# A change to a kernel

A Trainium2 kernel in raw Bass. Each change is traced through the code before it is run; then its result is given, and at the end why.

## The inputs

From the reference program:

~~~python
D_MODEL = 1024
BATCH = 1
SEQ = 512
DEPTH = 1
D_CONV = D_MODEL
CONV_A_WIDTH = 31
D_RNN = 1536
N_RNN_HEADS = 16
RNN_HEAD_DIM = D_RNN // N_RNN_HEADS
CONV_B_WIDTH = 4
LRU_C = 8.0
D_FF = 4 * D_MODEL
EPS = 1e-6
SPLITS = (D_CONV, D_CONV, D_RNN, D_RNN, D_MODEL, D_MODEL)
D_IN = sum(SPLITS)
DEPTH_2 = 2
N_A_LAYERS = DEPTH_2 // 2
N_B_LAYERS = DEPTH_2 - N_A_LAYERS
HGRN_EXPAND = 128
HGRN_HEADS = D_MODEL // HGRN_EXPAND
HGRN_DK = HGRN_EXPAND
HGRN_DV = D_MODEL // HGRN_HEADS
HGRN_CHUNK = 64
MLA_HEADS = 16
MLA_NOPE = 128
MLA_ROPE = 64
MLA_V = 128
MLA_Q_LORA = 256
MLA_KV_LORA = 256
ROPE_THETA = 10000.0
QBLOCK = 128
D_FF_2 = 4 * D_MODEL
_drawn_inputs = setup_inputs
def setup_inputs(seed=0):
    out = dict(first_inputs(seed))
    for name, value in second_inputs(seed + 1).items():
        if name != "x":
            out[name + "_2"] = value
    return out
def setup_inputs(seed=0):
    import zlib
    import numpy as np
    out = dict(_drawn_inputs(seed))
    spreads = {}
    factors = {'g_mix': 4.281,
     'conv_a_b': 2.858,
     'ln_g': 5.279,
     'ln_b': 6.024,
     'b_rg_a': 8.0,
     'b_rg_x': 8.0,
     'g_mlp': 2.754,
     'hgrn_norm_2': 3.411,
     'hgrn_g_norm_2': 4.615,
     'mla_norm_2': 8.0,
     'mla_q_norm_2': 8.0,
     'kv_in_norm_2': 8.0,
     'kv_norm_2': 8.0,
     'final_norm_2': 8.806,
     'mlp_norm_2': 3.877}
    for name, (base, spread) in spreads.items():
        noise = np.random.default_rng([zlib.crc32(name.encode()), seed]).standard_normal(out[name].shape)
        drawn = base * np.exp(spread * noise) if base else spread * noise
        out[name] = __import__('jax').numpy.asarray(drawn.astype(out[name].dtype))
    for name, factor in factors.items():
        out[name] = (out[name] * factor).astype(out[name].dtype)
    return out
~~~

## The kernel

This version passes the check below. Parts that the changes do not touch are left out, as marked.

~~~python
from contextlib import ExitStack
import numpy as np
import concourse.bass as bass
from concourse import mybir
P = 128
T = 512
TB = T // P
D = 1024
KD = D // P
D_RNN = 1536
RT = D_RNN // P
TAPS_A = 31
TAPS_B = 4
HEADS_H = 8
HEADS_M = 16
NOPE, ROPE = 128, 64
LORA = 256
D_FF = 4096
Q_FF = D_FF // 4
SCALE = float(NOPE + ROPE) ** -0.5
LEVELS = (64, 32, 16, 8, 4, 2, 1)
Y_BANKS = (4, 5, 6, 0, 1, 2, 3, 4)
BO_BANKS = (6, 7, 0, 1)
EPS = 1e-6
# ... lines 25 to 27 left out
ALU = mybir.AluOpType
ACT = mybir.ActivationFunctionType
AX = mybir.AxisListType.X
VECTOR_WIDTHS = [
# ... lines 32 to 37 left out
COLUMN = {}
# ... lines 39 to 42 left out
N_COLUMNS = _at
CHUNKS = [("ug", 8), ("xb", 6), ("sb", 4), ("gb", 6), ("sa", 4), ("bandya", 8), ("bo", 8), ("wo", 4),
          ("mlp0", 32), ("hg", 16), ("hwo", 4), ("mlp1", 32), ("kvq", 4), ("att", 8), ("mwo", 8),
          ("mlp2", 32)]
FIRST = {}
# ... lines 48 to 51 left out
N_CHUNKS = _at
MASK_COLUMNS = len(LEVELS) * 64 + P
BAND = [(0, 0), (1, 0), (0, 1), (1, 1), (2, 1), (1, 2), (2, 2)]
def build_program(nc, a, out):
    ctx = ExitStack()
    with ctx:
        top = [nc.sbuf_base + (-nc.sbuf_base) % 32]
        def place(name, shape, dt, at=None):
            size = int(np.prod(shape[1:])) * (1 if dt == U8 else 4)
            where = top[0] if at is None else at
            if at is None:
                top[0] += size + (-size) % 32
            return nc.alloc_sbuf_tensor_at(name, list(shape), dt, offset=where), where
        def sem(name):
            return ctx.enter_context(nc.semaphore(name))
        raw, _ = place("raw", [P, 2, 2048], F32)
        w_hi, _ = place("w_hi", [P, 2, 2048], F32R)
        w_lo, _ = place("w_lo", [P, 2, 2048], F32R)
# ... lines 70 to 75 left out
        X, _ = place("X", [P, KD, T], F32)
        XH, a_xh = place("XH", [P, KD, T], F32R)
        XL, _ = place("XL", [P, KD, T], F32R)
        S = top[0]
        TILE = T * 4
        x_tm, _ = place("x_tm", [P, TB, D], F32, S)
        CO, _ = place("CO", [P, KD, T], F32, S)
        LR, _ = place("LR", [P, 6, T], F32, S)
        MH, _ = place("MH", [P, KD, T], F32R, S)
        V, _ = place("V", [P, RT, T], F32, S + 8 * TILE)
        VGH, _ = place("VGH", [P, RT, T], F32R, S + 8 * TILE)
        G, _ = place("G", [P, RT, T], F32, S + 20 * TILE)
        VGL, _ = place("VGL", [P, RT, T], F32R, S + 20 * TILE)
        XBR_MORE = RT * 4 * 4
        XBR, _ = place("XBR", [P, RT, 4 + T], F32, S + 20 * TILE)
        SBG, _ = place("SBG", [P, KD, T], F32, S + 32 * TILE + XBR_MORE)
        ML, _ = place("ML", [P, KD, T], F32R, S + 32 * TILE + XBR_MORE)
        GA, _ = place("GA", [P, KD, T], F32, S + 40 * TILE + XBR_MORE)
        M, _ = place("M", [P, KD, T], F32, S + 40 * TILE + XBR_MORE)
        PAD = TAPS_A - 1
        UP, _ = place("UP", [P, 2, PAD + T], F32, a_tmp + 2 * TILE)
        VH, _ = place("VH", [P, 3, T], F32R, a_tmp)
        VL, _ = place("VL", [P, 3, T], F32R, a_tmp + 3 * TILE)
        assert a_rst == a_tmp + 4 * TILE
        at_end = S + 48 * TILE + XBR_MORE
        FH, _ = place("FH", [P, KD, T], F32R, S)
        FL, _ = place("FL", [P, KD, T], F32R, S + KD * TILE)
        base = S
        OH, _ = place("OH", [P, KD, T], F32R, base)
        OL, _ = place("OL", [P, KD, T], F32R, base + 8 * TILE)
# ... lines 106 to 120 left out
        AH, _ = place("AH", [P, HEADS_M, T], F32R, a_xh)
        AL, _ = place("AL", [P, HEADS_M, T], F32R, S)
        base = S + 16 * TILE
        KN, _ = place("KN", [P, 4, T], F32, base)
        QN, _ = place("QN", [P, 4, T], F32, base + 4 * TILE)
        VT, _ = place("VT", [P, TB, 512], F32, base + 8 * TILE)
        TRIANGLE = TB * (TB + 1) // 2 * P
        PM, _ = place("PM", [P, 2, TRIANGLE], F32, base + 12 * TILE)
        PT, _ = place("PT", [P, TRIANGLE], F32, base + 17 * TILE)
        QR, _ = place("QR", [P, 4, T], F32, base + 20 * TILE)
        KR, _ = place("KR", [P, T], F32, base + 24 * TILE)
# ... lines 132 to 135 left out
        CKH, _ = place("CKH", [P, 2, T], F32R, base + 28 * TILE)
        CKL, _ = place("CKL", [P, 2, T], F32R, base + 30 * TILE)
        CQH, _ = place("CQH", [P, 2, T], F32R, a_tmp)
        CQL, _ = place("CQL", [P, 2, T], F32R, a_tmp + 2 * TILE)
        CQ, _ = place("CQ", [P, 8, T], F32, S + 8 * TILE)
        CK, _ = place("CK", [P, 8, T], F32, S)
# ... lines 142 to 146 left out
        ps = ctx.enter_context(nc.psum_tensor("ps", [P, 8, T], F32))
# ... lines 148 to 150 left out
        halves = sem("halves")
# ... lines 152 to 158 left out
        S_ = {}
        def s_(name):
            if name not in S_:
                S_[name] = sem(name)
            return S_[name]
# ... lines 164 to 171 left out
        def att(name, value):
            return s_(taken_over[name][0]), value + taken_over[name][1]
# ... lines 174 to 181 left out
        def signals(n, what):
            if kind_of[n] == "norm":
                if what in ("hi", "lo"):
                    return 0 if n == "n_fin1" else KD
                return 1 if what in ("ln", "inv") else KD
            if kind_of[n] == "scaled":
                if what in ("hi", "lo"):
                    return KD
                return 0 if n in ("n_hg", "n_mla") else {"sq": KD, "add": KD - 1, "mean": 1, "ln": 1, "inv": 1}[what]
            if kind_of[n] == "small":
                return 1 if what in ("mean", "ln", "inv") else 2
            return {"mlp": {"t": 4 + 32, "sq": 32, "fh": 32, "fl": 4 + 32, "dn": 4 + 32}, "sum": {"x": 4 + KD}}[kind_of[n]][what]
        def sig(n, what):
            return s_(kind_of[n] + "_" + what)
        def at(n, what, value):
            stages = kinds[kind_of[n]]
            return sig(n, what), value + sum(signals(m, what) for m in stages[:stages.index(n)])
        def half_at(c, j=1):
            return 2 * c + (5 + j)
        def col(name, k=0, n=1):
            return vec[:, COLUMN[name] + k:COLUMN[name] + k + n]
        def dcol(name, k):
            return vec[:, bass.ds(k + COLUMN[name], 1)]
        def w8(t, s, n):
            v = t[:, s].rearrange("p (k n) -> p k n", k=8)
            return [v[:, k, n * P:(n + 1) * P] for k in range(8)]
        def w1(t, s, kt):
            v = t[:, s, 0:kt * P].rearrange("p (k n) -> p k n", k=kt)
            return [v[:, k] for k in range(kt)]
        def rows(b):
            return slice(b * (b + 1) // 2 * P, (b + 1) * (b + 2) // 2 * P)
        def y_half(n):
            return y_tm[:, n % TB, n // TB * 512:n // TB * 512 + 512]
        class Count:
            def __init__(self, eng, name):
                self.eng, self.sem, self.at = eng, s_(name), 0
            def put(self, instruction):
                instruction.then_inc(self.sem, 1)
                self.at = self.at + 1
                return self.at
            def wait(self, value=None):
                self.eng.wait_ge(self.sem, self.at if value is None else value)
        def inverse_act(act, n, width, dst=None):
            act.activation(rst[:, 0], ps[:, 7], ACT.Ln, bias=col("eps"), scale=1.0 / width).then_inc(sig(n, "ln"), 1)
            act.wait_ge(*at(n, "ln", 1))
            act.activation(rst[:, 1] if dst is None else dst, rst[:, 0], ACT.Exp, scale=-0.5)\
                .then_inc(sig(n, "inv"), 1)
        def norm_act(act, n, ready, split=True, first=None):
            for k in range(KD):
                act.wait_ge(*ready(k))
                if k >= 4:
                    act.wait_ge(*at(n, "mean", k - 3))
# ... lines 234 to 242 left out
        def norm_pe(pe, n):
            for k in range(KD):
                pe.wait_ge(*at(n, "sq", k + 1))
                pe.matmul(ps[:, 7], ones[:], tmp[:, k % 4], start=k == 0, stop=k == KD - 1)\
                    .then_inc(sig(n, "mean"), 1)
        def norm_dve(dve, n, gain, off=0, split=True, invert=True):
            if invert:
                dve.wait_ge(*at(n, "inv", 1))
            for k in range(KD + 1):
                if k < KD:
                    if split and k >= 2:
                        dve.wait_ge(*at(n, "lo", k - 1))
                    dve.scalar_tensor_tensor(tmp[:, 2 + k % 2] if split else X[:, k], X[:, k],
                                             col(gain, off + k), rst[:, 1], ALU.mult, ALU.mult)\
                        .then_inc(sig(n, "t"), 1)
                if split and k >= 1:
                    dve.wait_ge(*at(n, "hi", k))
                    dve.tensor_tensor(XL[:, k - 1], tmp[:, 2 + (k - 1) % 2], XH[:, k - 1].bitcast(F32),
                                      ALU.subtract).then_inc(sig(n, "lo"), 1)
        def scaled_act(act, n, k, ready, gain, off=0, xh=XH):
            act.wait_ge(*ready)
            act.activation(xh[:, k], X[:, k], ACT.Copy, scale=col(gain, off + k)).then_inc(sig(n, "hi"), 1)
        def square_act(act, n, k):
            if k >= 4:
                act.wait_ge(*at(n, "add", k - 4 + (k == 4)))
            act.activation(tmp[:, k % 4], X[:, k], ACT.Square).then_inc(sig(n, "sq"), 1)
        def rest_act(act, n):
            act.wait_ge(*at(n, "mean", 1))
            inverse_act(act, n, D)
        def scaled_dve(dve, n, k, gain, off=0, xh=XH, xl=XL):
            dve.wait_ge(*at(n, "hi", k + 1))
            dve.scalar_tensor_tensor(xl[:, k], X[:, k], col(gain, off + k), xh[:, k].bitcast(F32), ALU.mult,
                                     ALU.subtract).then_inc(sig(n, "lo"), 1)
        def square_dve(dve, n, k):
            if k == 0:
                return
            dve.wait_ge(*at(n, "sq", k + 1))
            if k >= 2:
                dve.wait_ge(*at(n, "add", k - 1))
            dve.tensor_tensor(rst[:, 0], rst[:, 0] if k >= 2 else tmp[:, 0], tmp[:, k % 4], ALU.add)\
                .then_inc(sig(n, "add"), 1)
        def squares_pe(pe, n):
            pe.wait_ge(*at(n, "add", KD - 1))
            pe.matmul(ps[:, 7], ones[:], rst[:, 0], start=True, stop=True).then_inc(sig(n, "mean"), 1)
        block = ctx.enter_context(nc.Block())
        @block.sync
        def _(sp):
# ... lines 290 to 295 left out
            def slot_free(c):
                sp.wait_ge(lo_done, c + 1)
            def load8(c, s, w, col0, row0=0, waited=False):
                if not waited:
                    slot_free(c)
                v = raw[:, s].rearrange("p (k n) -> p k n", k=8)
                for h in range(2):
                    sp.dma_start(v[:, 4 * h:4 * h + 4],
                                 w[bass.ds(row0 + 512 * h, 512), bass.ds(col0, 256)]
                                 .rearrange("(k p) n -> p k n", p=P)).then_inc(raw_in[s], 16)
            def load1(c, s, w, col0, kt):
                slot_free(c)
                v = raw[:, s, 0:kt * P].rearrange("p (k n) -> p k n", k=kt)
                for h in range(2):
                    sp.dma_start(v[:, h * kt // 2:(h + 1) * kt // 2],
                                 w[h * kt * P // 2:(h + 1) * kt * P // 2, bass.ds(col0, P)]
                                 .rearrange("(k p) n -> p k n", p=P)).then_inc(raw_in[s], 16)
            w_in = a["w_in"]
            def load_pairs(stage, iters, col0):
                c = FIRST[stage]
                with sp.Fori(0, iters) as i:
                    for s in range(2):
                        load8(2 * i + c + s, s, w_in, i * 512 + 256 * s + col0)
# ... lines 319 to 361 left out
            def load_mlp(c, up, down):
                with sp.Fori(0, 4) as q:
                    with sp.Fori(0, 2) as i:
                        for s in range(2):
                            load8(8 * q + 2 * i + c + s, s, up, q * Q_FF + i * 512 + 256 * s)
                    with sp.Fori(0, 2) as i:
                        for s in range(2):
                            load8(8 * q + 2 * i + c + 4 + s, s, down, i * 512 + 256 * s, q * Q_FF)
# ... lines 370 to 418 left out
            for b, (ready, n) in enumerate((("y_act", 3), ("y_dve", 3), ("y_act", 4), ("y_dve", 4))):
                sp.wait_ge(s_(ready), n)
                sp.dma_start(out[0, b * P:(b + 1) * P], y_tm[:, b]).then_inc(out_done, 16)
            sp.wait_ge(out_done, 16 * TB)
# ... lines 423 to 425 left out
            def split_lo(c, s):
                pool.wait_ge(hi_done, c + 1)
                pool.tensor_tensor(w_lo[:, s], raw[:, s], w_hi[:, s].bitcast(F32), ALU.subtract)\
                    .then_inc(lo_done, 1)
# ... lines 430 to 440 left out
        def _(act):
            def split_hi(c, s):
                act.wait_ge(raw_in[s], 16 * (c - s) + 32)
                act.wait_ge(halves, 2 * c + 2)
                act.activation(w_hi[:, s], raw[:, s], ACT.Copy).then_inc(hi_done, 1)
            for k in range(KD):
                act.wait_ge(s_("x_turned"), k + 1)
# ... lines 448 to 454 left out
            def four_columns(stage, i, dst, func, bias, off=0):
                c = FIRST[stage]
                for j in range(4):
                    act.wait_ge(halves, half_at(2 * i + c + j // 2, j % 2))
                    act.activation(dst[:, bass.ds(4 * i + j, 1), off:off + T], ps[:, j:j + 1], func,
                                   bias=dcol("b_in", 4 * i + bias + j)).then_inc(ev, 1)
                    if j % 2:
                        split_hi(2 * i + c + j // 2 + 2, j // 2)
            def columns(stage, iters, dst, func, bias, off=0):
                with act.Fori(0, iters) as i:
                    four_columns(stage, i, dst, func, bias, off)
# ... lines 466 to 477 left out
            def gelu_act(g):
                for j in range(3):
                    if g:
                        act.wait_ge(s_("gb_g"), 3 * g - 2 + j)
                    act.wait_ge(ev, 4 + 36 + 3 * g + j + 1)
                    act.activation(ps[:, 4 + j], G[:, 3 * g + j], ACT.Square).then_inc(s_("gb_zz"), 1)
                for j in range(3):
                    act.wait_ge(s_("gb_p"), 3 * g + j + 1)
                    act.activation(ps[:, 4 + j], ps[:, 4 + j], ACT.Tanh, scale=0.7978845608028654)\
                        .then_inc(s_("gb_th"), 1)
# ... lines 488 to 557 left out
            def sum_act(st, chunks, n, gain, off=0, xh=XH):
                per = KD // chunks
                for k in range(KD):
                    if k % per == 0:
                        split_hi(FIRST[st] + k // per + 2, k // per % 2)
                    scaled_act(act, n, k, at(st, "x", k + 5), gain, off, xh)
                    square_act(act, n, k)
                rest_act(act, n)
            def mlp_act(n, after):
                c = FIRST[n]
                def up(q):
                    with act.Fori(0, 2) as i:
                        for j in range(4):
                            act.wait_ge(*at(n, "t", 8 * q + 4 * i + j + 5))
                            act.activation(FH[:, bass.ds(4 * i + j, 1)], tmp[:, j % 2:j % 2 + 1], ACT.Square)\
                                .then_inc(sig(n, "fh"), 1)
                            if j % 2:
                                split_hi(8 * q + 2 * i + c + j // 2 + 2, j // 2)
# ... lines 576 to 590 left out
            def after_mlp0(k):
                act.wait_ge(*at("mlp0", "dn", 28 + k + 1))
                act.activation(XH[:, k], X[:, k], ACT.Copy, scale=small[:, 48 + k:49 + k]).then_inc(sig("n_hg", "hi"), 1)
                if k >= 2:
                    act.wait_ge(s_("f_add"), max(2 * k - 4, 2))
                act.activation(tmp[:, k % 2], X[:, k], ACT.Square).then_inc(s_("f_sq"), 1)
                act.activation(tmp[:, 2 + k % 2], X[:, k], ACT.Square, scale=col("g_final", k)).then_inc(s_("f_sq"), 1)
# ... lines 598 to 607 left out
            def gates_act(h, before=True):
                act.wait_ge(s_("h_q0"), h + 1)
                act.activation(HSG[:, 0], HZ[:], ACT.Sigmoid).then_inc(s_("hq_sg"), 1)
                act.wait_ge(s_("h_f0"), h + 1)
                act.activation(HF[:], HF[:], ACT.Sigmoid).then_inc(s_("hf_sg"), 1)
                split_hi(2 * h + c + 2, 0)
            def out_gate_act(h, n):
                act.wait_ge(s_("h_g0"), h + 1)
                act.activation(HSG[:, 1], HGATE[:, n], ACT.Sigmoid).then_inc(s_("hg_sg"), 1)
            def decays_act(h, n):
                act.wait_ge(s_("hf_done"), h + 1)
                act.activation(HF[:], HF[:], ACT.Ln).then_inc(s_("h_ln"), 1)
                act.wait_ge(s_("h_scan"), h + 1)
                act.activation(HEB[:, n], HF[:], ACT.Exp).then_inc(s_("h_eb"), 1)
                act.wait_ge(s_("h_kd_arg"), h + 1)
                act.activation(HKD[:, n], HKD[:, n], ACT.Exp).then_inc(s_("h_kd_e"), 1)
                for l in range(len(LEVELS)):
                    act.wait_ge(s_("h_arg"), 14 * h + 2 * l + 2)
                    act.activation(HE[:, l], HE[:, l], ACT.Exp).then_inc(s_("h_e"), 1)
                split_hi(2 * h + c + 3, 1)
            def values_act(h, n):
                act.wait_ge(s_("h_vt"), h + 1)
                act.activation(HV[:, n].rearrange("p b v -> p (b v)"), ps[:, 3], ACT.Copy).then_inc(s_("h_v"), 1)
# ... lines 631 to 662 left out
            def after_mlp1(k):
                scaled_act(act, "n_mla", k, at("mlp1", "dn", 28 + k + 1), "mla_norm_2")
                square_act(act, "n_kv", k)
# ... lines 666 to 672 left out
            def small_squares(n, W):
                for k in range(2):
                    act.wait_ge(*at(n, "c", k + 1))
                    act.activation(W[:, 4 + k], W[:, k], ACT.Square).then_inc(sig(n, "sq"), 1)
            def small_rest(n, W, hi):
                act.wait_ge(*at(n, "mean", 1))
                inverse_act(act, n, LORA, W[:, 6])
                for k in range(2):
                    act.wait_ge(*at(n, "t", k + 1))
                    act.activation(hi[:, k], W[:, 2 + k], ACT.Copy).then_inc(sig(n, "hi"), 1)
# ... lines 683 to 691 left out
            with act.Fori(0, 4) as i:
# ... lines 693 to 706 left out
                def exps(h):
                    for b in range(TB):
                        act.wait_ge(*att("a_nmax", 16 * i + 4 * h + b + 1))
                        act.wait_ge(*att("a_pt", 16 * i + 4 * h + b + 1))
                        act.activation(PM[:, h % 2, rows(b)], ps[:, b, 0:(b + 1) * P], ACT.Exp,
                                       bias=small[:, 100 + b:101 + b], scale=SCALE,
                                       accum_out=small[:, 104 + b:105 + b]).then_inc(att("a_exp", 0)[0], 1)
                def turned(h):
                    for b in range(TB):
                        act.wait_ge(*att("a_pt", 16 * i + 4 * h + b + 9))
                        act.wait_ge(*att("a_pv", 4 * i + h + 1))
                        act.activation(PT[:, rows(b)], ps[:, 4 + b % 2, 0:(b + 1) * P], ACT.Copy).then_inc(att("a_ptc", 0)[0], 1)
                def out_hi(h):
                    act.wait_ge(*att("a_pv", 4 * i + h + 2))
                    act.activation(AH[:, bass.ds(4 * i + h, 1)], ps[:, 6:7], ACT.Copy).then_inc(att("ah_done", 0)[0], 1)
# ... lines 722 to 728 left out
            def after_mlp2(k):
                act.wait_ge(*at("mlp2", "dn", 28 + k + 1))
                if k >= 4:
                    act.wait_ge(s_("y_add"), max(k - 4, 1))
                act.activation(tmp[:, k % 4], X[:, k], ACT.Square).then_inc(s_("y_sq"), 1)
                act.activation(X[:, k], X[:, k], ACT.Copy, scale=col("final_norm_2", k)).then_inc(s_("y_gain"), 1)
# ... lines 735 to 746 left out
        def _(dve):
# ... lines 748 to 777 left out
            dve.tensor_scalar(e, ch, 2.0, None, ALU.mult).then_inc(s_("ch_done"), 1)
            dve.wait_ge(*at("n_mix", "lo", KD))
            dve.memset(UP[:, :, 0:PAD], 0.0).then_inc(s_("pads"), 1)
            dve.wait_ge(s_("pads"), 2)
# ... lines 782 to 810 left out
            for i in range(3):
                for k in range(TAPS_B):
                    for j in range(4):
# ... lines 814 to 824 left out
                        else:
                            dve.wait_ge(part, 12 * i + 4 * (k - 1) + j + 1)
                            dve.scalar_tensor_tensor(dst, src, w, acc, ALU.mult, ALU.add)\
                                .then_inc(part if k < TAPS_B - 1 else s_("v_done"), 1)
            dve.wait_ge(s_("v_done"), RT)
            conv_a(3)
# ... lines 831 to 865 left out
            def gate_input(i):
                for j in range(3):
                    dve.tensor_scalar(VH[:, j:j + 1], V[:, bass.ds(3 * i + j, 1)], 1.0, None, ALU.mult).then_inc(s_("vh_done"), 1)
                for j in range(3):
                    dve.wait_ge(s_("vh_done"), 3 * i + j + 1)
                    dve.tensor_tensor(VL[:, j:j + 1], V[:, bass.ds(3 * i + j, 1)], VH[:, j:j + 1].bitcast(F32),
                                      ALU.subtract).then_inc(s_("vl_done"), 1)
# ... lines 873 to 876 left out
            for k in range(KD):
                dve.wait_ge(s_("uh_done"), k + 1)
                dve.tensor_tensor(XL[:, k], CO[:, k], XH[:, k].bitcast(F32), ALU.subtract).then_inc(s_("ul_done"), 1)
            def group(i, last=False):
                tiles = [(j, bass.ds(3 * i + j, 1), 3 * i + j + 1) for j in range(3)]
                dve.wait_ge(halves, half_at(2 * i + c))
# ... lines 883 to 934 left out
            def residual(n, c, per, banks_free, m, after):
# ... lines 936 to 938 left out
                for k in range(KD):
                    dve.wait_ge(halves, half_at(c + k // 2, k % 2) if per == 2 else half_at(c + k))
                    dve.tensor_tensor(X[:, k], X[:, k], ps[:, k % 4], ALU.add).then_inc(xs, 1)
                    if k:
# ... lines 943 to 947 left out
            def mlp_dve(n, after):
                c = FIRST[n]
                def up(q):
                    with dve.Fori(0, 2) as i:
                        for j in range(4):
                            f = 8 * q + 4 * i + j
                            t, t2 = tmp[:, j % 2:j % 2 + 1], tmp[:, 2 + j % 2:3 + j % 2]
                            dve.wait_ge(halves, half_at(8 * q + 2 * i + c + j // 2, j % 2))
                            dve.wait_ge(*at(n, "fl", f + 3))
                            dve.scalar_tensor_tensor(t, ps[:, j:j + 1], 0.0, rst[:, 1:2], ALU.max, ALU.mult)\
                                .then_inc(sig(n, "t"), 1)
                            dve.wait_ge(*at(n, "t", f + 5))
                            dve.tensor_tensor(t2, t, t, ALU.mult).then_inc(sig(n, "sq"), 1)
                            dve.wait_ge(*at(n, "sq", f + 1))
                            dve.wait_ge(*at(n, "fh", f + 1))
                            dve.tensor_tensor(FL[:, bass.ds(4 * i + j, 1)], t2, FH[:, bass.ds(4 * i + j, 1)].bitcast(F32),
                                              ALU.subtract).then_inc(sig(n, "fl"), 1)
# ... lines 965 to 977 left out
                after(KD - 1)
            def sum_scaled(st, per, banks_free, n, gain, off=0, xh=XH, xl=XL):
                m = n[2:]
                dve.sem_inc(sig(m, "fl"), 4)
                dve.sem_inc(sig(m, "t"), 4)
                def after(k):
                    scaled_dve(dve, n, k, gain, off, xh, xl)
                    square_dve(dve, n, k)
                residual(st, FIRST[st], per, banks_free, m, after)
                dve.wait_ge(*at(n, "inv", 1))
# ... lines 988 to 992 left out
            def after_mlp0(k):
                dve.wait_ge(*at("n_hg", "hi", k + 1))
                dve.scalar_tensor_tensor(XL[:, k], X[:, k], small[:, 48 + k:49 + k], XH[:, k].bitcast(F32), ALU.mult,
                                         ALU.subtract).then_inc(sig("n_hg", "lo"), 1)
                if k == 0:
                    return
                for n, acc in enumerate((HZ, HF)):
                    dve.wait_ge(s_("f_sq"), 2 * k + n + 1)
                    if k >= 2:
                        dve.wait_ge(s_("f_add"), 2 * (k - 2) + n + 1)
                    dve.tensor_tensor(acc[:], acc[:] if k >= 2 else tmp[:, 2 * n], tmp[:, 2 * n + k % 2], ALU.add)\
                        .then_inc(s_("f_add"), 1)
            dve.wait_ge(s_("f_gain"), 1)
            mlp_dve("mlp0", after_mlp0)
            dve.memset(HP[:], 0.0).then_inc(s_("h_ready"), 1)
            dve.wait_ge(consts_in, 32 + 32)
# ... lines 1009 to 1028 left out
            def gates_dve(h):
                dve.wait_ge(halves, half_at(2 * h + c, 1))
                dve.tensor_tensor(HZ[:], ps[:, 0], HR[:], ALU.mult).then_inc(s_("h_q0"), 1)
                dve.tensor_tensor(HF[:], ps[:, 1], HR[:], ALU.mult).then_inc(s_("h_f0"), 1)
            def levels_dve(h):
                for l in range(len(LEVELS) + 1):
# ... lines 1035 to 1038 left out
                    if l == 0:
                        dve.copy_predicated(HP[:], masks[:, 7 * 256:9 * 256], ps[:, 6]).then_inc(s_("h_g_free"), 1)
                    else:
                        m = LEVELS[l - 1]
                        dve.copy_predicated(
# ... lines 1044 to 1046 left out
            def decays_dve(h, n):
# ... lines 1048 to 1061 left out
                b4 = b.rearrange("p (c t) -> p c t", t=P)
                last = b4[:, :, P - 1:P].to_broadcast([P, TB, P])
                dve.tensor_tensor(HKD[:, n].rearrange("p (c t) -> p c t", t=P), last, b4, ALU.subtract)\
                    .then_inc(s_("h_kd_arg"), 1)
                for l, m in enumerate(LEVELS):
                    bv = b.rearrange("p (g u t) -> p g u t", u=2, t=m)
                    ev = HE[:, l].rearrange("p (g u t) -> p g u t", u=2, t=m)
# ... lines 1069 to 1071 left out
            def rest_dve(h, n):
                dve.wait_ge(halves, half_at(2 * h + c + 1, 1))
                dve.tensor_tensor(HVF[:], ps[:, 3], HR[:], ALU.mult).then_inc(s_("h_vf"), 1)
                dve.tensor_tensor(HGATE[:, n], ps[:, 2], HR[:], ALU.mult).then_inc(s_("h_g0"), 1)
            def decayed_dve(h, n):
# ... lines 1077 to 1080 left out
                dve.tensor_tensor(HKD[:, n], HKD[:, n], HK[:], ALU.mult).then_inc(s_("h_kd"), 1)
                for l, m in enumerate(LEVELS):
                    ev = HE[:, l].rearrange("p (g u t) -> p g u t", u=2, t=m)
                    qv = HQ[:].rearrange("p (g u t) -> p g u t", u=2, t=m)
# ... lines 1085 to 1088 left out
            def head_dve(h, n, more=True):
# ... lines 1090 to 1098 left out
                for b_ in range(3):
                    st = ps[:, 7, b_ * P:(b_ + 1) * P]
                    if b_ == 0:
                        dve.tensor_copy(HS[:, 0], st).then_inc(s_("h_s"), 1)
                    else:
                        dve.wait_ge(s_("h_s"), 3 * h + b_)
                        dve.scalar_tensor_tensor(HS[:, b_], HS[:, b_ - 1], HEB[:, n, b_ * P + P - 1:b_ * P + P], st,
# ... lines 1106 to 1131 left out
            def after_mlp1(k):
                scaled_dve(dve, "n_mla", k, "mla_norm_2")
                square_dve(dve, "n_kv", k)
            mlp_dve("mlp1", after_mlp1)
            for k in range(KD):
                scaled_dve(dve, "n_kv", k, "kv_in_norm_2", 0, XH2, XL2)
            dve.wait_ge(*at("n_kv", "inv", 1))
            c = FIRST["kvq"]
            def small_copy(n, W, bank, ready):
                for k in range(2):
                    dve.wait_ge(halves, ready[k])
                    dve.tensor_tensor(W[:, k], ps[:, bank + k], rst[:, 1], ALU.mult).then_inc(sig(n, "c"), 1)
            def small_norm_dve(n, W, gain, hi, lo):
                dve.wait_ge(*at(n, "inv", 1))
                for k in range(2):
                    dve.scalar_tensor_tensor(W[:, 2 + k], W[:, k], col(gain, k), W[:, 6], ALU.mult, ALU.mult)\
                        .then_inc(sig(n, "t"), 1)
                for k in range(2):
                    dve.wait_ge(*at(n, "hi", k + 1))
                    dve.tensor_tensor(lo[:, k], W[:, 2 + k], hi[:, k].bitcast(F32), ALU.subtract).then_inc(sig(n, "lo"), 1)
            small_copy("cq", CQ, 4, [half_at(c), half_at(c + 1)])
            small_copy("ckv", CK, 0, [half_at(c + 2, 0), half_at(c + 2, 1)])
# ... lines 1154 to 1165 left out
            small_norm_dve("ckv", CK, "kv_norm_2", CKH, CKL)
            dve.wait_ge(*at("ckv", "lo", 2))
            dve.wait_ge(*at("cq", "lo", 2))
            dve.sem_inc(att("al_done", 0)[0], 1)
            with dve.Fori(0, 4) as i:
# ... lines 1171 to 1178 left out
                def row_max(h):
                    for b in range(TB):
                        t = 16 * i + 4 * h + b
                        dg = ps[:, b, b * P:(b + 1) * P]
                        dve.wait_ge(*att("a_qk", t + 1))
                        dve.tensor_tensor(dg, dg, neg_t[:], ALU.add).then_inc(att("a_mask", 0)[0], 1)
                        dve.wait_ge(*att("a_mask", t + 1))
                        dve.tensor_reduce(small[:, 96 + b:97 + b], ps[:, b, 0:(b + 1) * P], AX, ALU.max)\
                            .then_inc(att("a_max", 0)[0], 1)
                        dve.wait_ge(*att("a_max", t + 1))
                        dve.tensor_scalar(small[:, 100 + b:101 + b], small[:, 96 + b:97 + b], -SCALE, None, ALU.mult)\
                            .then_inc(att("a_nmax", 0)[0], 1)
                def scale_rows(h):
                    for b in range(TB):
                        t = 16 * i + 4 * h + b
                        dve.wait_ge(*att("a_exp", t + 5))
                        dve.reciprocal(small[:, 108 + b:109 + b], small[:, 104 + b:105 + b]).then_inc(att("a_rs", 0)[0], 1)
                        dve.wait_ge(*att("a_rs", t + 1))
                        dve.tensor_scalar(PM[:, h % 2, rows(b)], PM[:, h % 2, rows(b)], small[:, 108 + b:109 + b], None,
                                          ALU.mult).then_inc(att("a_pm", 0)[0], 1)
# ... lines 1199 to 1208 left out
            def after_mlp2(k):
                if k == 0:
                    return
                dve.wait_ge(s_("y_sq"), k + 1)
                if k >= 2:
                    dve.wait_ge(s_("y_add"), k - 1)
                dve.tensor_tensor(rst[:, 0], rst[:, 0] if k >= 2 else tmp[:, 0], tmp[:, k % 4], ALU.add)\
                    .then_inc(s_("y_add"), 1)
            mlp_dve("mlp2", after_mlp2)
            dve.wait_ge(s_("y_inv"), 2)
            for n in range(1, 2 * TB, 2):
# ... lines 1220 to 1223 left out
        def _(pe):
            pe.sem_inc(halves, 4)
            pe.wait_ge(ident_in, 16)
            for k in range(KD):
# ... lines 1228 to 1232 left out
                mm.then_inc(s_("x_turned"), 1)
            def product(dst, his, los, xh, xl, start=True, stop=True):
                n = len(his)
                for k in range(n):
                    pe.matmul(dst, his[k], xh[k], start=start and k == 0, stop=False)
                    pe.matmul(dst, his[k], xl[k], start=False, stop=False)
                    mm = pe.matmul(dst, los[k], xh[k], start=False, stop=stop and k == n - 1)
                return mm
            def product_x(dst, his, los, xh, xl, start=True, stop=True):
                n = len(his)
                for k in range(n):
                    pe.matmul(dst, xh[k], his[k], start=start and k == 0, stop=False)
                    pe.matmul(dst, xh[k], los[k], start=False, stop=False)
                    mm = pe.matmul(dst, xl[k], his[k], start=False, stop=stop and k == n - 1)
                return mm
            def tiles(t, n=KD, first=0):
                return [t[:, first + k] for k in range(n)]
            def chunk_in(c):
                pe.wait_ge(lo_done, c + 3)
            def half8(s, n, bank, xh, xl):
                product(ps[:, bank], w8(w_hi, s, n), w8(w_lo, s, n), tiles(xh), tiles(xl)).then_inc(halves, 1)
            def pair(s, bank, xh, xl, ready=None):
                h = [w8(w_hi, s, n) for n in range(2)]
                l = [w8(w_lo, s, n) for n in range(2)]
                for k in range(KD):
                    if ready is not None:
                        pe.wait_ge(*ready(k))
                    for n in range(2):
                        dst = ps[:, bank + n]
                        pe.matmul(dst, h[n][k], xh[:, k], start=k == 0, stop=False)
                        pe.matmul(dst, h[n][k], xl[:, k], start=False, stop=False)
                        mm = pe.matmul(dst, l[n][k], xh[:, k], start=False, stop=k == KD - 1)
                        if k == KD - 1:
                            mm.then_inc(halves, 1)
            pe.wait_ge(consts_in, 32)
            norm_pe(pe, "n_mix")
            def plain(c, iters, ev, xh, xl, ready=None):
                with pe.Fori(0, iters) as i:
                    for j in range(2):
                        chunk_in(2 * i + c + j)
                        pe.wait_ge(*ev(4 * i + 2 * j + 2))
                        if j == 0 and ready is not None:
                            pair(0, 0, xh, xl, ready)
                        else:
                            half8(j, 0, 2 * j, xh, xl)
                            half8(j, 1, 2 * j + 1, xh, xl)
            def z_bank(first):
                return lambda v: (s_("z_evac"), v + first)
            plain(FIRST["ug"], 4, z_bank(0), XH, XL, lambda k: at("n_mix", "lo", k + 1))
            plain(FIRST["xb"], 3, z_bank(16), XH, XL)
            plain(FIRST["sb"], 2, z_bank(28), XH, XL)
# ... lines 1284 to 1289 left out
            for i in range(2):
                for j in range(2):
                    chunk_in(2 * i + c + j)
                    pe.wait_ge(s_("z_evac"), 48 + 4 * i + 2 * j + 2)
                    half8(j, 0, 2 * j, XH, XL)
                    half8(j, 1, 2 * j + 1, XH, XL)
                if i == 0:
                    pe.wait_ge(s_("xc_add"), KD - 1)
                    pe.matmul(ps[:, 7], ones[:], rst[:, 0], start=True, stop=True).then_inc(s_("var_mm"), 1)
            c = FIRST["bandya"]
            pe.wait_ge(s_("ln_inv"), 1)
            pe.wait_ge(s_("z_evac"), 4 + 56)
            pe.wait_ge(s_("gb_g"), RT)
            def band_ya(i, banks_free=None):
                chunk_in(2 * i + c)
                pe.wait_ge(s_("vl_done"), 3 * i + 3)
                if banks_free is not None:
                    pe.wait_ge(*banks_free)
                for gate in range(2):
                    for o in range(3):
                        ks = [n for n, (r, q) in enumerate(BAND) if q == o]
                        wt = [[t[:, 0, (7 * gate + n) * P:(7 * gate + n + 1) * P] for n in ks] for t in (w_hi, w_lo)]
                        mm = product(ps[:, 3 * gate + o], wt[0], wt[1],
                                     [VH[:, BAND[n][0]] for n in ks], [VL[:, BAND[n][0]] for n in ks])
                    mm.then_inc(halves, 1)
                chunk_in(2 * i + c + 1)
                pe.wait_ge(s_("ma_done"), 2 * i + 2)
                pair(1, 6, XH, XL, lambda k: (s_("ul_done"), k + 1))
            band_ya(0)
            with pe.Fori(1, 4) as i:
                band_ya(i, (s_("lru_r"), 3 * i))
            def single(c, kt, ev, xh, xl, banks=(0, 1, 2, 3), ready=None):
                with pe.Fori(0, 2) as i:
                    for j in range(4):
                        chunk_in(4 * i + c + j)
                        pe.wait_ge(*ev(4 * i + j + 1))
                        h, l = w1(w_hi, j % 2, kt), w1(w_lo, j % 2, kt)
                        for k in range(kt):
                            if ready is not None and j == 0:
                                pe.wait_ge(*ready(k))
                            mm = product(ps[:, banks[j]], [h[k]], [l[k]], [xh[:, k]], [xl[:, k]],
                                         start=k == 0, stop=k == kt - 1)
                            if k in (kt // 2 - 1, kt - 1):
                                mm.then_inc(halves, 1)
            pe.wait_ge(s_("ma_done"), 2 + KD)
            single(FIRST["bo"], RT, lambda v: (s_("yb_evac"), v), VGH, VGL, BO_BANKS, lambda k: (s_("vg_lo"), k + 1))
            plain(FIRST["wo"], 2, lambda v: at("wo", "x", v), MH, ML, lambda k: (s_("ml_done"), k + 1))
            def mlp_pe(n, xh, xl):
                c = FIRST[n]
                def up(q, i, first=False):
                    for j in range(2):
                        chunk_in(8 * q + 2 * i + c + j)
                        pe.wait_ge(*at(n, "dn", 8 * q + 2 * j + 2))
                        pe.wait_ge(*at(n, "t", 8 * q + 4 * i + 2 * j + 2))
                        if first and j == 0:
                            pair(0, 0, xh, xl, lambda k: at("n_" + n, "lo", k + 1))
                            squares_pe(pe, "n_" + n)
                        else:
                            half8(j, 0, 2 * j, xh, xl)
                            half8(j, 1, 2 * j + 1, xh, xl)
                def down(q):
                    with pe.Fori(0, 2) as i:
                        for j in range(2):
                            chunk_in(8 * q + 2 * i + c + 4 + j)
                            if j:
                                pe.wait_ge(*at(n, "t", 8 * q + 12))
                            pe.wait_ge(*at(n, "dn", 8 * q + 4 * i + 2 * j + 2))
                            if j == 0:
                                pe.wait_ge(*at(n, "t", 8 * q + 10))
                                pair(0, 0, FH, FL, lambda k: at(n, "fl", 8 * q + 5 + k))
                            else:
                                half8(1, 0, 2, FH, FL)
                                half8(1, 1, 3, FH, FL)
                up(0, 0, first=True)
                up(0, 1)
                down(0)
                with pe.Fori(1, 4) as q:
                    with pe.Fori(0, 2) as i:
                        up(q, i)
                    down(q)
            mlp_pe("mlp0", XH, XL)
            c = FIRST["hg"]
            def gates_pe(h):
                chunk_in(2 * h + c)
                pair(0, 0, XH, XL, lambda k: at("n_hg", "lo", k + 1))
            def rest_pe(h):
                chunk_in(2 * h + c + 1)
                pair(1, 2, XH, XL)
            def turn_values(h):
                pe.wait_ge(s_("h_vf"), h + 1)
                for b in range(TB):
                    mm = pe.transpose(ps[:, 3, b * P:(b + 1) * P], HVF[:, b * P:(b + 1) * P], ident[:])
                mm.then_inc(s_("h_vt"), 1)
            def head_pe(h, n, more=True):
                if more:
                    pe.wait_ge(s_("h_q0"), h + 1)
                    pe.wait_ge(s_("h_f0"), h + 1)
                    gates_pe(h + 1)
                pe.wait_ge(s_("h_t1"), h + 1)
                pe.wait_ge(s_("h_qk"), 14 * h + 14)
                for b in range(TB):
                    t = slice(b * P, (b + 1) * P)
                    mm = pe.matmul(ps[:, 6, t], HK[:, t], HQ[:, t], start=True, stop=True)
                mm.then_inc(s_("h_g"), 1)
                for l, m in enumerate(LEVELS):
                    if l >= 2:
                        pe.wait_ge(s_("h_g_free"), 8 * h + l)
# ... lines 1397 to 1418 left out
                for b in range(TB):
                    t = slice(b * P, (b + 1) * P)
                    mm = pe.matmul(ps[:, 6, t], HV[:, n, b], HP[:, t], start=True, stop=b == 0)
                    if b:
# ... lines 1423 to 1427 left out
                pe.matmul(ps[:, 7], ones[:], tmp[:, 0], start=True, stop=True).then_inc(s_("h_mean"), 1)
            pe.wait_ge(*at("mlp0", "dn", 34))
            gates_pe(0)
            pe.wait_ge(s_("f_add"), 2 * (KD - 1))
            pe.matmul(ps[:, 7], ones[:], HZ[:], start=True, stop=True).then_inc(s_("f_sums"), 1)
            pe.matmul(ps[:, 6], ones[:], HF[:], start=True, stop=True).then_inc(s_("f_mm"), 2)
            pe.wait_ge(*at("mlp0", "dn", 36))
            rest_pe(0)
            turn_values(0)
# ... lines 1437 to 1440 left out
            head_pe(7, 1, more=False)
            plain(FIRST["hwo"], 2, lambda v: at("hwo", "x", v), OH, OL, lambda k: (s_("ho_done"), k + 1))
            mlp_pe("mlp1", XH, XL)
            c = FIRST["kvq"]
            def one_tile(c, s, bank, xh, xl, ready=None):
                chunk_in(c)
                h, l = w1(w_hi, s, 8), w1(w_lo, s, 8)
                for k in range(KD):
                    if ready is not None:
                        pe.wait_ge(*ready(k))
                    mm = product(ps[:, bank], [h[k]], [l[k]], [xh[:, k]], [xl[:, k]], start=k == 0, stop=k == KD - 1)
                    if k in (KD // 2 - 1, KD - 1):
                        mm.then_inc(halves, 1)
            def small_norm_pe(n, W):
                for k in range(2):
                    pe.wait_ge(*at(n, "sq", k + 1))
                    mm = pe.matmul(ps[:, 7], ones[:], W[:, 4 + k], start=k == 0, stop=k == 1)
                mm.then_inc(sig(n, "mean"), 1)
            one_tile(c, 0, 4, XH, XL, lambda k: at("n_mla", "lo", k + 1))
            one_tile(c + 1, 1, 5, XH, XL)
            squares_pe(pe, "n_kv")
            chunk_in(c + 2)
            pe.wait_ge(*at("mlp1", "dn", 36))
            pair(0, 0, XH2, XL2, lambda k: at("n_kv", "lo", k + 1))
            small_norm_pe("cq", CQ)
            one_tile(c + 3, 1, 2, XH2, XL2)
# ... lines 1467 to 1471 left out
            c = FIRST["att"]
            pe.wait_ge(*at("cq", "lo", 2))
            pe.sem_inc(att("a_pt", 0)[0], 8)
            pe.sem_inc(att("a_pv", 0)[0], 1)
            with pe.Fori(0, 4) as i:
                def part(t, s, at, k, step, n):
                    return [t[:, s, at + q * step:at + q * step + n] for q in range(k)]
                chunk_in(2 * i + c)
                pe.wait_ge(*att("a_exp", 16 * i + 4))
                for h in range(4):
                    mm = product(ps[:, h], part(w_hi, 0, h * P, 2, 512, P), part(w_lo, 0, h * P, 2, 512, P),
                                 tiles(CQH, 2), tiles(CQL, 2))
                mm.then_inc(halves, 1)
                for h in range(2):
                    mm = product(ps[:, 4 + h], part(w_hi, 0, 1024 + h * P, 2, 256, P),
                                 part(w_lo, 0, 1024 + h * P, 2, 256, P), tiles(CQH, 2), tiles(CQL, 2))
                mm.then_inc(halves, 1)
                chunk_in(2 * i + c + 1)
                for h in range(4):
                    if h == 0:
                        pe.wait_ge(*at("ckv", "lo", 2))
                    pe.wait_ge(*att("qn_done", 4 * i + h + 1))
                    mm = product(ps[:, h], part(w_hi, 1, h * P, 2, 512, P), part(w_lo, 1, h * P, 2, 512, P),
                                 tiles(CKH, 2), tiles(CKL, 2))
                    if h == 0:
# ... lines 1497 to 1502 left out
                for b in range(TB):
                    if b == 2:
                        pe.wait_ge(*att("qr_done", 2 * i + 2))
                    mm = product_x(ps[:, 4 + b], part(w_hi, 1, 1024, 2, 512, 512), part(w_lo, 1, 1024, 2, 512, 512),
                                   [CKH[:, k, b * P:(b + 1) * P] for k in range(2)],
                                   [CKL[:, k, b * P:(b + 1) * P] for k in range(2)])
                mm.then_inc(halves, 1)
                def scores(h):
                    r = slice(ROPE * (h % 2), ROPE * (h % 2) + ROPE)
                    for b in range(TB):
                        n = (b + 1) * P
                        pe.wait_ge(*att("a_exp", 16 * i + 4 * h + b + 1))
                        pe.matmul(ps[:, b, 0:n], QN[:, h, b * P:n], KN[:, h, 0:n], start=True, stop=False)
                        pe.matmul(ps[:, b, 0:n], QR[r, h // 2, b * P:n], KR[r, 0:n], start=False, stop=True)\
                            .then_inc(att("a_qk", 0)[0], 1)
                def turn(h):
                    for b in range(TB):
                        t = 16 * i + 4 * h + b
                        pe.wait_ge(*att("a_pm", t + 1))
                        pe.wait_ge(*att("a_ptc", t + 1))
                        for j in range(b + 1):
                            mm = pe.transpose(ps[:, 4 + b % 2, j * P:(j + 1) * P],
                                              PM[:, h % 2, rows(b)][:, j * P:(j + 1) * P], ident[:])
                        mm.then_inc(att("a_pt", 0)[0], 1)
                def weigh(h):
                    pe.wait_ge(*att("al_done", 4 * i + h + 1))
                    for b in range(TB):
                        pe.wait_ge(*att("a_ptc", 16 * i + 4 * h + b + 3))
                        for j in range(b + 1):
                            mm = pe.matmul(ps[:, 6, b * P:(b + 1) * P], VT[:, j, h * P:(h + 1) * P],
                                           PT[:, rows(b)][:, j * P:(j + 1) * P], start=j == 0, stop=j == b)
                    mm.then_inc(att("a_pv", 0)[0], 1)
# ... lines 1535 to 1537 left out
                for h in range(4):
                    if h < 3:
                        scores(h + 1)
                    turn(h)
                    weigh(h)
            pe.wait_ge(*att("al_done", 1 + HEADS_M))
            single(FIRST["mwo"], 16, lambda v: at("mwo", "x", v), AH, AL)
            mlp_pe("mlp2", XH2, XL2)
            def turn_back(n):
                if Y_BANKS[n] < 4:
                    pe.wait_ge(*at("mlp2", "dn", 33 + Y_BANKS[n]))
                for j in range(4):
                    k = 4 * (n // TB) + j
                    pe.wait_ge(s_("y_gain"), k + 1)
                    mm = pe.transpose(ps[:, Y_BANKS[n], j * P:(j + 1) * P], X[:, k, n % TB * P:(n % TB + 1) * P], ident[:])
                mm.then_inc(s_("y_turned"), 1)
# ... lines 1554 to 1563 left out
def level_masks():
    s, t = np.arange(P)[:, None], np.arange(P)[None, :]
    out = [((s // (2 * m) == t // (2 * m)) & (s % (2 * m) < m))[:, np.arange(P) % (2 * m) >= m] for m in LEVELS]
    return np.ascontiguousarray(np.concatenate(out + [s == t], axis=1).astype(np.float32))
def rotary():
    half = ROPE // 2
    inv_freq = np.float32(10000.0) ** (-np.arange(half, dtype=np.float32) / np.float32(half))
    ang = (np.arange(T, dtype=np.float32)[:, None] * inv_freq[None, :]).T
    cos, sin = np.cos(ang), np.sin(ang)
    swap = np.zeros((P, P), np.float32)
    swap[np.arange(P), np.arange(P) ^ half] = 1.0
    return np.concatenate([cos] * 4), np.concatenate([-sin, sin] * 2), swap
def constants():
    cos, sin, swap = rotary()
    r = np.ones((P, T), np.float32)
    r[:, ::P] = 0.0
    return {
        "ident": np.eye(P, dtype=np.float32), "ones": np.ones((P, P), np.float32),
        "level_masks": level_masks(), "reset": r, "cos": cos, "sin": sin, "swap": swap,
        "neg": np.triu(np.full((P, P), -1e30, np.float32), 1),
    }
def pack_vectors(inputs):
    cols = []
    for name, n in VECTOR_WIDTHS:
        if name == "eps":
            v = np.full((P, 1), EPS, np.float32)
        elif name in ("conv_a_w", "conv_b_w"):
            w = np.asarray(inputs[name])[0]
            v = w.reshape(w.shape[0], -1, P).transpose(2, 1, 0).reshape(P, n)
        else:
            v = np.asarray(inputs[name]).reshape(n, P).T
        cols.append(v)
    return np.ascontiguousarray(np.concatenate(cols, axis=1))
WEIGHTS = ["w_in", "w_a_out", "w_rg_a", "w_rg_x", "w_b_out", "w_o", "w_1", "w_2", "hgrn_w_q_2", "hgrn_w_f_2",
           "hgrn_w_i_2", "hgrn_w_g_2", "hgrn_w_o_2", "mla_w_dq_2", "mla_w_uq_2", "mla_w_o_2"]
PLAIN = ["x", "kv_w_dkv_2", "kv_w_uk_2", "kv_w_uv_2", "mlp_w_up_2", "mlp_w_down_2"]
def kernel(**inputs):
# ... lines 1601 to 1607 left out
    for name, v in arrays.items():
        sent[f"in_{name}"] = v
        ap = nc.dram_tensor(f"in_{name}", v.shape, mybir.dt.from_np(v.dtype), kind="ExternalInput").ap()
        aps[name] = ap[0] if name in WEIGHTS else ap
    out = nc.dram_tensor("out_0", (1, T, D), F32, kind="ExternalOutput").ap()
    build_program(nc, aps, out)
# ... lines 1614 to 1616 left out
~~~

## The check

Each version is built for the chip and then run in the instruction-level simulator with its race detector on. The run must end, and the outputs must be finite and agree with the reference within bounds. A version can fail by a data race, a semaphore race, a deadlock, NaN or inf, wrong values, a read of memory that it has not written, or a refusal by the build. The simulator fills memory that was never written with NaN and refuses most reads of bytes that still belong to an earlier tile.

## Change 1, to the kernel above

~~~diff
--- before.py
+++ after.py
@@ -1334,6 +1334,22 @@
             pe.wait_ge(s_("ma_done"), 2 + KD)
             single(FIRST["bo"], RT, lambda v: (s_("yb_evac"), v), VGH, VGL, BO_BANKS, lambda k: (s_("vg_lo"), k + 1))
             plain(FIRST["wo"], 2, lambda v: at("wo", "x", v), MH, ML, lambda k: (s_("ml_done"), k + 1))
+            def pair_rows(s, bank, xh, xl, turned, ready=None):
+                h = [w8(w_hi, s, n) for n in range(2)]
+                l = [w8(w_lo, s, n) for n in range(2)]
+                for turn in range(2):
+                    if turn:
+                        pe.wait_ge(s_("rows_turn"), turned)
+                    for k in range(KD):
+                        if ready is not None and turn == 0:
+                            pe.wait_ge(*ready(k))
+                        for p, (w, x) in enumerate(((h, xh), (h, xl), (l, xh))):
+                            for n in range(2):
+                                r = slice(64 * (n ^ turn), 64 * (n ^ turn) + 64)
+                                mm = pe.matmul(ps[:, bank + n], w[n][k][r], x[r, k],
+                                               start=turn == 0 and k == 0 and p == 0, stop=turn == 1 and k == KD - 1 and p == 2)
+                                if k == KD - 1 and p == 2:
+                                    mm.then_inc(halves if turn else s_("rows_turn"), 1)
             def mlp_pe(n, xh, xl):
                 c = FIRST[n]
                 def up(q, i, first=False):
@@ -1342,11 +1358,12 @@
                         pe.wait_ge(*at(n, "dn", 8 * q + 2 * j + 2))
                         pe.wait_ge(*at(n, "t", 8 * q + 4 * i + 2 * j + 2))
                         if first and j == 0:
-                            pair(0, 0, xh, xl, lambda k: at("n_" + n, "lo", k + 1))
+                            turned = 32 * ("mlp0", "mlp1", "mlp2").index(n) + 8 * q + 4 * i + 2 * j + 2
+                            pair_rows(0, 0, xh, xl, turned, lambda k: at("n_" + n, "lo", k + 1))
                             squares_pe(pe, "n_" + n)
                         else:
-                            half8(j, 0, 2 * j, xh, xl)
-                            half8(j, 1, 2 * j + 1, xh, xl)
+                            turned = 32 * ("mlp0", "mlp1", "mlp2").index(n) + 8 * q + 4 * i + 2 * j + 2
+                            pair_rows(j, 2 * j, xh, xl, turned)
                 def down(q):
                     with pe.Fori(0, 2) as i:
                         for j in range(2):
~~~

### Trace

1. The diff, in order.
   - Hunk 1 adds `pair_rows(s, bank, xh, xl, turned, ready)`. It reads `w_hi`/`w_lo` slot s and `xh`/`xl` in 64-partition halves and writes PSUM banks `bank` and `bank+1`. It increments `halves` and a new semaphore `rows_turn`, and waits on `rows_turn`.
   - Hunk 2, first branch: the first chunk of each MLP uses `pair_rows` in place of `pair`, with a computed `turned`.
   - Hunk 2, else branch: two `half8` calls become one `pair_rows(j, 2 * j, xh, xl, turned)`. `down` is untouched.

2. Operands. `w8` yields `v[:, k, n * P:(n + 1) * P]`, which is [128, 128]. `[r]` takes partitions 0-63 or 64-127, giving [64, 128]. `x[r, k]` gives [64, 512] from the same partitions. The output is `ps[:, bank + n]`, 128 partitions by 512 fp32, exactly one bank. Stationary and moving operands start together at 0 or 64, which the Trainium skill on TensorE allows as row tile positions. The printed `QR[r, h // 2, b * P:n]` against `KR[r, 0:n]` already places a 64-row tile at 64, though in F32. For F32R no printed skill rule forbids a row tile: the PSUM page says only that float32r forces the full column group, and M=128 needs that group anyway.

3. Arithmetic. Turn 0: n=0 uses rows 0-63 (`0 ^ 0`) into bank+0, and n=1 uses rows 64-127 into bank+1. Turn 1: n=0 uses rows 64-127 and n=1 uses rows 0-63. Each bank therefore receives both halves of K. Each half gets the three products (h,xh), (h,xl), (l,xh) for eight k, or 24 matmuls per bank per turn and 48 in all. `product` summed the same three terms over full rows, 24 matmuls. Nothing is doubled or dropped; only the order of the sum differs.

4. Flags. `start=turn == 0 and k == 0 and p == 0` is true once per bank, on that bank's first matmul. Does the start for n=1 clear the sum of n=0? It clears one 2 KiB bank, and n=1 is in another. At turn 1 `start` is false, so the bits set in turn 0 make the new half add. `stop` is true only on the final matmul of each bank.

5. Row tiles in one bank. The Trainium skill on PSUM says different row tiles must not write one bank at the same time. Within turn 0, bank+0 is written only by rows 0-63 and bank+1 only by rows 64-127. Turn 1 exchanges them, so the crossing needs an order. `pe.wait_ge(s_("rows_turn"), turned)` stands before the first turn-1 matmul, and the increment sits on the last turn-0 matmul of each n (`k == KD - 1 and p == 2`), two per call. Both are attached to matmuls, hence completion signals, and each tile's earlier matmuls complete before its last. The crossing is closed.

6. The count `turned`. Each `pair_rows` call adds 2. Trips: mlp0 q=0,i=0,j=0 gives 2; j=1 gives 4; i=1 gives 6 and 8. Then q=1,i=0,j=0 gives 10, and q=3,i=1,j=1 gives 24+4+2+2=32. There are 16 calls per MLP, so 32 per MLP. mlp1's first is 32+2=34, after 32 already counted; mlp2's last is 64+32=96. No other printed line increments `rows_turn`, and no clear appears. Could increments of a later call meet an earlier wait? Those calls are issued behind the wait on the same queue, and the target equals the whole total so far, so neither increment of the current pair can be missing.

7. Can the wait hang? It depends only on PE matmuls already issued ahead of it, whose own waits precede them. No other engine must advance between turn 0 and turn 1 for those matmuls, except through `ready(k)` at turn 0. That wait is on `at("n_" + n, "lo", k + 1)`, produced by `scaled_dve`. The old `pair` waited on the same values in the same order.

8. `ready` is skipped at turn 1. By then turn 0 has waited for every k from 0 to 7, and `lo` follows `hi` in `scaled_dve` (`dve.wait_ge(*at(n, "hi", k + 1))`). Reads of both `xh` and `xl` are covered in all partitions.

9. Bank reuse. The new call opens both banks at once, where `half8` opened them one by one. `up` waits `at(n, "t", 8 * q + 4 * i + 2 * j + 2)`. `t` starts 4 ahead by `dve.sem_inc(sig(m, "t"), 4)`, so for i=1,j=0,q=0 the wait 6 means two `t` results: banks 0 and 1 evacuated. For j=1 it is 8: banks 2 and 3. `dn` at `8 * q + 2 * j + 2` likewise names the second of the two banks. The lines of `residual` and `mlp_dve` that increment `dn` are left out; the waits standing before the writes are unchanged and already name both banks.

10. `halves`. Two increments per call, on the last turn-1 matmul of n=0 then n=1, so chunk totals stay at 2. `half_at(c, 0)` = 2c+5 must mean bank 2j is complete. Could the n=1 tile finish first, as it sits in another row tile? The Trainium skill on TensorE says matmuls are monotone in start and end even when packed in different row groups, so n=0 signals first. DVE then reads bank 2j while n=1 may still write bank 2j+1; those are different banks.

11. Weight reuse. `split_hi(c)` waits `halves` at 2c+2, which is the end of chunk c-2 (2(c-2)+6). The last increment of that chunk now comes on the last of 96 matmuls and so follows all reads of `w_hi` and `w_lo`. `split_lo` follows `hi_done`. ACT's splits in `up` follow `t` of both halves, which arrive later but in the same order, so no cycle forms.

12. Neighbours. `squares_pe` writes bank 7 with 128 rows, disjoint from banks 0 and 1. A following call writes banks 2 and 3 while the previous turn 1 may still write 0 and 1: disjoint. `down` runs `pair` at full rows on banks 0 and 1 only after `t` at 8q+10, hence after evacuation.

13. Names and build. `n` inside `pair_rows` is a local integer; in `up` it is the MLP's name, so `.index(n)` finds it. In the Fori trips `turned` is an integer plus a register expression. Printed register expressions put the register term first, though `8 * q` has an integer on the left of a product. Nothing printed shows integer-first addition refused. One more semaphore is made; the total cannot be formed from printed lines, and the reuse in `taken_over` leaves some doubt against the limit.

14. Weighing. The riskiest access is the turn-1 accumulation into a bank that the other row tile wrote in turn 0, closed by the `rows_turn` wait on both tiles' last matmuls. The `halves` order across tiles rests on in-order matmul completion. Remaining doubts are the builder's handling of the new expression, F32R in 64-row tiles and the semaphore count, none of which is shown to fail. The forecast is a pass.

Verdict before the run: it passes the check (chance of passing: 74 in 100).

### Result

The version passed the check. It also gave the right result on a Trainium2 chip.

## Why change 1 passed

A near version failed with a data race:

~~~text
PsumBankConflict: PSUM bank conflict (core 0): PE WRITE(ps) and the earlier PE WRITE(ps) both use PSUM bank 0, partitions 0-31, and nothing orders them: the earlier instruction is PE instruction #2234 and engine PE is only synchronized with PE instructions through #2185. PSUM collision: two Tensor Engine matmuls from different row tiles (stationary operands at SBUF partitions 0 and 64, tiling mode 64x128) write the same PSUM bank quadrant (partitions 0-127 and 0-127) without ordering. The PE array runs different row tiles of one tiling mode concurrently; on trn2 this is NRT error 1004 (PSUM_COLLISION) at 4 or more fp32 columns per matmul and silently wrong sums at 1-2 columns.
[cut]
~~~

From that version to this one:

~~~diff
--- before.py
+++ after.py
@@ -1335,19 +1335,20 @@
             single(FIRST["bo"], RT, lambda v: (s_("yb_evac"), v), VGH, VGL, BO_BANKS, lambda k: (s_("vg_lo"), k + 1))
             plain(FIRST["wo"], 2, lambda v: at("wo", "x", v), MH, ML, lambda k: (s_("ml_done"), k + 1))
-            def pair_rows(s, bank, xh, xl, ready=None):
+            def pair_rows(s, bank, xh, xl, turned, ready=None):
                 h = [w8(w_hi, s, n) for n in range(2)]
                 l = [w8(w_lo, s, n) for n in range(2)]
-                for k in range(KD):
-                    if ready is not None:
-                        pe.wait_ge(*ready(k))
-                    for w, x in ((h, xh), (h, xl), (l, xh)):
-                        for turn in range(2):
+                for turn in range(2):
+                    if turn:
+                        pe.wait_ge(s_("rows_turn"), turned)
+                    for k in range(KD):
+                        if ready is not None and turn == 0:
+                            pe.wait_ge(*ready(k))
+                        for p, (w, x) in enumerate(((h, xh), (h, xl), (l, xh))):
                             for n in range(2):
                                 r = slice(64 * (n ^ turn), 64 * (n ^ turn) + 64)
-                                last = w is l and k == KD - 1 and turn == 1
-                                mm = pe.matmul(ps[:, bank + n], w[n][k][r], x[r, k], start=k == 0 and w is h and x is xh
-                                               and turn == 0, stop=last)
-                                if last:
-                                    mm.then_inc(halves, 1)
+                                mm = pe.matmul(ps[:, bank + n], w[n][k][r], x[r, k],
+                                               start=turn == 0 and k == 0 and p == 0, stop=turn == 1 and k == KD - 1 and p == 2)
+                                if k == KD - 1 and p == 2:
+                                    mm.then_inc(halves if turn else s_("rows_turn"), 1)
             def mlp_pe(n, xh, xl):
                 c = FIRST[n]
@@ -1358,8 +1359,10 @@
                         pe.wait_ge(*at(n, "t", 8 * q + 4 * i + 2 * j + 2))
                         if first and j == 0:
-                            pair_rows(0, 0, xh, xl, lambda k: at("n_" + n, "lo", k + 1))
+                            turned = 32 * ("mlp0", "mlp1", "mlp2").index(n) + 8 * q + 4 * i + 2 * j + 2
+                            pair_rows(0, 0, xh, xl, turned, lambda k: at("n_" + n, "lo", k + 1))
                             squares_pe(pe, "n_" + n)
                         else:
-                            pair_rows(j, 2 * j, xh, xl)
+                            turned = 32 * ("mlp0", "mlp1", "mlp2").index(n) + 8 * q + 4 * i + 2 * j + 2
+                            pair_rows(j, 2 * j, xh, xl, turned)
                 def down(q):
                     with pe.Fori(0, 2) as i:
~~~

The easiest break is bank `bank + n` passing from one row tile to the other. At turn 0, n=0 uses rows 0-63 into `bank`; at turn 1 it uses rows 64-127 into the same bank. The PSUM skill page states the rule: different row tiles may not write one bank × quadrant at the same time, and software must order them; queue order alone does not.

`pe.wait_ge(s_("rows_turn"), turned)` supplies that order. Both last turn-0 matmuls carry the increment, and `turned` (2, 4, 6, 8, 10 … 32, then 34 … 96) equals everything issued so far, so the wait needs both tiles finished.

The near version had `for turn in range(2)` inside the k and product loops, with no wait. After one product, n=0 moved from partition 0 to partition 64 into bank 0, with only a bank-1 matmul between. Its message names just this: two PE writes to bank 0, operands at partitions 0 and 64, tiling mode 64x128, PE synchronized only through #2185 against the earlier write #2234. Which loop trip the pair belongs to is not printed.

Moving `turn` outermost makes one crossing per call, and `start` only at turn 0 keeps the sum.

The trace in hindsight. The forecast was right. Step 5 decided it: it named the crossing of row tiles in one bank and closed it with the `rows_turn` wait; step 6 recounts correctly (2 per call, 16 calls per MLP, 32, 34, 96). The 48 matmuls per bank, 96 per call and the `halves` target 2c+2 also recount. The result settles the doubts of step 13 (the integer-first `turned` expression and the extra semaphore) and step 2's doubt about F32R in 64-row tiles: the version built, passed, and gave the right result on the chip. Step 9 leaned on unprinted `dn` increments; the pass bears it out without showing those lines.

To carry over. When a matmul is split into row tiles of one tiling mode that accumulate into the same PSUM bank, check that a completion wait or an explicit drain stands after the earlier tile's last matmul and before the other tile's first write there, and that a wait's count covers that matmul's increment.
